# A change to a kernel

A Trainium2 kernel in raw Bass. Each change is traced through the code before it is run; then its result is given, and at the end why.

## The inputs

From the reference program:

~~~python
D_MODEL = 1024
BATCH = 1
SEQ = 512
DEPTH = 2
DEC_BATCH = 8
DEC_SEQ = 8
PAST_LEN = 256
PAGE_SIZE = 128
D_ATTN = D_MODEL // 2
ATTN_HEAD_DIM = 64
N_ATTN_HEADS = D_ATTN // ATTN_HEAD_DIM
ATTN_SCALE = ATTN_HEAD_DIM ** -0.5
D_REC = D_MODEL - D_ATTN
REC_EXPAND = 128
N_REC_HEADS = D_REC // REC_EXPAND
REC_DV = D_REC // N_REC_HEADS
REC_CHUNK = 64
D_FF = 4 * D_MODEL
DILATED_PATTERNS = ((128, 1), (512, 4), (2048, 16))
MAX_WINDOW = max(w for w, _ in DILATED_PATTERNS)
BAND_BLOCK = 128
NUM_BUCKETS = 32
MAX_DISTANCE = MAX_WINDOW
RMS_EPS = 1e-6
NEG_INF = -1e30
MIN_FORGET = 1e-30
IN_COLS = 4 * D_REC + 3 * D_ATTN
kernel_name = "hymba_hgrn2_dilated_swa_decoder_step"
_drawn_inputs = setup_inputs
def setup_inputs(seed: int = 0) -> dict:
    key = jax.random.key(seed)
    ks = jax.random.split(key, 18)
    f32 = jnp.float32
    nrm = lambda k, shape, scale: scale * jax.random.normal(k, shape, f32)
    win = min(MAX_WINDOW, PAST_LEN)
    return {
        "x_prompt": nrm(ks[0], (BATCH, SEQ, D_MODEL), 1.0),
        "x_sample": nrm(ks[1], (DEC_BATCH, DEC_SEQ, D_MODEL), 1.0),
        "state_hgrn": nrm(ks[2], (DEPTH, DEC_BATCH, N_REC_HEADS, REC_EXPAND, REC_DV), 0.5),
        "cache_k": nrm(ks[3], (DEPTH, DEC_BATCH, win, N_ATTN_HEADS, ATTN_HEAD_DIM), 1.0),
        "cache_v": nrm(ks[4], (DEPTH, DEC_BATCH, win, N_ATTN_HEADS, ATTN_HEAD_DIM), 1.0),
        "rel_bias": nrm(ks[5], (NUM_BUCKETS, N_ATTN_HEADS), 0.5),
        "lb_raw": nrm(ks[6], (DEPTH, D_REC), 0.5),
        "w_in": nrm(ks[7], (DEPTH, D_MODEL, IN_COLS), D_MODEL ** -0.5),
        "w_out": nrm(ks[8], (DEPTH, D_MODEL, D_MODEL), D_MODEL ** -0.5),
        "w_up": nrm(ks[9], (DEPTH, D_MODEL, D_FF), D_MODEL ** -0.5),
        "w_down": nrm(ks[10], (DEPTH, D_FF, D_MODEL), D_FF ** -0.5),
        "g_mix_pre": 1.0 + nrm(ks[11], (DEPTH, D_MODEL), 0.02),
        "g_mix_post": 1.0 + nrm(ks[12], (DEPTH, D_MODEL), 0.02),
        "g_mlp_pre": 1.0 + nrm(ks[13], (DEPTH, D_MODEL), 0.02),
        "g_mlp_post": 1.0 + nrm(ks[14], (DEPTH, D_MODEL), 0.02),
        "g_rec_out": 1.0 + nrm(ks[15], (DEPTH, D_REC), 0.02),
        "g_attn_out": 1.0 + nrm(ks[16], (DEPTH, D_ATTN), 0.02),
    }
def setup_inputs(seed=0):
    import zlib
    import numpy as np
    out = dict(_drawn_inputs(seed))
    spreads = {}
    factors = {'g_mix_post': 3.021,
     'g_mlp_pre': 3.179,
     'g_mlp_post': 9.603,
     'g_rec_out': 18.788,
     'g_attn_out': 10.838}
    for name, (base, spread) in spreads.items():
        noise = np.random.default_rng([zlib.crc32(name.encode()), seed]).standard_normal(out[name].shape)
        drawn = base * np.exp(spread * noise) if base else spread * noise
        out[name] = __import__('jax').numpy.asarray(drawn.astype(out[name].dtype))
    for name, factor in factors.items():
        out[name] = (out[name] * factor).astype(out[name].dtype)
    return out
~~~

## The kernel

This version passes the check below. Parts that the changes do not touch are left out, as marked.

~~~python
from collections import namedtuple
from contextlib import ExitStack
import numpy as np
import concourse.bass as bass
from concourse import mybir
F32 = mybir.dt.float32
F32R = mybir.dt.float32r
U8 = mybir.dt.uint8
ALU = mybir.AluOpType
ACT = mybir.ActivationFunctionType
AX = mybir.AxisListType
P = 128
DEPTH, D, FF = 2, 1024, 4096
TP, NB, TB = 512, 8, 8
TS = NB * TB
TT = TP + TS
KC = D // P
HR, HA, DH = 4, 8, 64
HP = HA // 2
# ... lines 20 to 31 left out
RING = 4
WIDE = (320, 256)
# ... lines 34 to 36 left out
Out = namedtuple("Out", "n l ph i kind h k tile loads last ev evn")
KINDS = ("F", "Q", "G", "I", "V", "QA", "K")
ORDER = (("F", "Q", "G", "QA", "K", "V", "I"), ("F", "Q", "G", "I", "QA", "K", "V"))
GEMM_BANKS = 2
AHEAD = 5
JB = ((4, 5, 6, 7), (0, 1, 2, 3))
# ... lines 43 to 48 stand in the diff
POST_AT = (18, 19, 21, 22, 24, 25)
SPREAD_BANKS = ((5, 6), (2, 7))
Q_ORDER = ((0, 1, 2, 3), (2, 3, 0, 1))
JOINT = (2, 3)
MIX = (0, 4, 1, 5, 2, 6, 3, 7)
HC = KC // 2
# ... lines 55 to 61 left out
BLOCK_AT = {E_A11: (0, 0), E_A22: (1, HC), E_A12: (0, HC), E_S3: (1, 0)}
SUM_AT = {E_S1: (2, 0), E_S2: (2, HC), E_S4: (3, 0)}
def phases():
    i_units = []
    for h in range(2):
        units = []
        for kind in ORDER[h]:
            o = KINDS.index(kind)
            if kind in ("I", "V"):
                for pair in range(2):
                    units.append(((4 * o + 2 * pair, 4 * o + 2 * pair + 1),
# ... lines 73 to 75 left out
        i_units.append(units)
    def o_units(h):
        return [((28 + k,), [("O", h, k, None)]) for k in range(KC)]
    def m_units(kind, q, halves):
        first = 36 + 16 * q + (8 if kind == "D" else 0)
# ... lines 81 to 83 left out
        ks = MIX if kind == "U" and q in JOINT else range(KC)
# ... lines 85 to 87 left out
    for name, kind, q, halves in (("U0A", "U", 0, (0,)), ("D0A", "D", 0, (0,))):
        seq.append((name, m_units(kind, q, halves)))
    u1 = m_units("U", 1, (0,))
    seq += [("U1A", u1[:U1_CUT]), ("OB", o_units(1)), ("U1A", u1[U1_CUT:])]
    for name, kind, q, halves in (("D1A", "D", 1, (0,)), ("U2", "U", 2, (0, 1)), ("D2", "J", 2, (0, 1)),
                                  ("U3", "U", 3, (0, 1)), ("D3", "J", 3, (0, 1)),
                                  ("U0B", "U", 0, (1,)), ("D0B", "D", 0, (1,)), ("U1B", "U", 1, (1,)), ("D1B", "D", 1, (1,))):
        seq.append((name, m_units(kind, q, halves)))
    return seq
def schedule():
    outs, loads, numbered, pairs, count = [], [], 0, 0, {"a": 0, "d": 0}
    for l in range(DEPTH):
        at = {}
        for ph, units in phases():
            for blocks, made in units:
                mine = tuple(range(len(loads), len(loads) + len(blocks)))
                loads += [l * BLOCKS + b for b in blocks]
                for j, (kind, h, k, tile) in enumerate(made):
                    if kind == "J":
                        outs.append(Out(-1, l, ph, at.get(ph, 0), kind, h, k, tile, mine, mine, "j", pairs))
# ... lines 108 to 114 stand in the diff
                                    mine if j == len(made) - 1 else (), ev, count[ev]))
                    at[ph] = at.get(ph, 0) + 1
    return outs, loads
def steps_at():
    at = {}
    def put(ph, i, *step):
        at.setdefault((ph, i), []).append(step)
# ... lines 122 to 274 left out
def norm_no(l, k, h):
    if k == 0:
        return h if l == 0 else 2 + 8 * (l - 1) + 5 + 2 * h
    return 2 + 8 * l + {1: 0, 2: 1, 3: 4}[k] + (1 if k == 3 and l == DEPTH - 1 else 2) * h
# ... lines 279 to 282 left out
    return o.kind == "U" and o.tile in JOINT
# ... lines 284 to 287 left out
def bank_of(o):
    return FIRST_BANKS[o.n] if o.n < len(FIRST_BANKS) else o.n % GEMM_BANKS
# ... lines 290 to 294 left out
def constants():
# ... lines 296 to 312 left out
    masks.append(left_of(1))
# ... lines 314 to 323 left out
class Steps:
# ... lines 325 to 329 left out
    def wait(self):
        self.eng.wait_ge(self.sem, self.n)
def build(nc, xT, w, par, lbr, relb, s0, kcT, vc, cst_d, msk_d, rel_d, yT, sp_o, kT_o, v_o, ss_o, rel_row, rel_scr):
    ctx = ExitStack()
    at = [1152]
    def place(name, shape, dt=F32, offset=None):
        size = int(np.prod(shape[1:])) * (1 if dt == U8 else 4)
        if offset is None:
            offset = at[0]
            at[0] += (size + 31) // 32 * 32
        return nc.alloc_sbuf_tensor_at(name, list(shape), dt, offset=offset)
    x = place("x", [P, KC, TT])
    raw = place("w_raw", [P, RING, KC, P])
    whi = place("w_high", [P, RING, KC, P], F32R)
    wlo = place("w_rest", [P, RING, KC, P], F32R)
    o_hh, o_hl, o_reg, o_key, o_vt, o_va = [], [], [], [], [], []
# ... lines 346 to 353 stand in the diff
            tiles.append(place(f"{name}{h}", shape, dt))
            if tiles is vt and h:
                at[0] += 4 * HP * TB
    o_f = at[0]
    at[0] += 4096
# ... lines 359 to 362 left out
    o_states = at[0]
# ... lines 364 to 378 left out
    prm = place("prm", [P, DEPTH, N_PAR])
    lb = place("lb", [P, DEPTH, HR])
    lbc = place("lbc", [P, 2, HR])
    lbi = place("lb_inv", [P, DEPTH, HR])
# ... lines 383 to 387 left out
    assert at[0] <= 229344, at[0]
# ... lines 389 to 396 left out
    def part(h, first):
        return o_reg[h] + 4 * WIDE[h] * first
    fz = [reg[h][:, 0:4, :] for h in range(2)]
    qq = [reg[h][:, 4:8, :] for h in range(2)]
    qa = [reg[h][:, 8:12, :] for h in range(2)]
    gg = [reg[h][:, 12:16, :] for h in range(2)]
    kb = [reg[h][:, 16:20, :] for h in range(2)]
# ... lines 404 to 411 stand in the diff
    t3_h = place("t3_high", [P, HC, n_a], F32R, offset=o_key[0])
    t3_l = place("t3_rest", [P, HC, n_a], F32R, offset=o_key[0] + 5120)
    t3_raw = place("t3_raw", [P, HC, n_a], offset=o_key[0] + 5120)
    t4_h = place("t4_high", [P, HC, n_a], F32R, offset=o_key[0] + 10240)
    t4_l = place("t4_rest", [P, HC, n_a], F32R, offset=o_key[1])
    t4_raw = place("t4_raw", [P, HC, n_a], offset=o_key[1])
    t2_hz = place("t2_high", [P, TS + HC * n_b], F32R, offset=o_key[1] + 5120)
    t2_l = place("t2_rest", [P, HC, n_b], F32R, offset=o_key[1] + 9472)
    t2_raw = place("t2_raw", [P, HC, n_b], offset=o_key[1] + 9472)
    ub = [place(f"u_b{e}", [P, 2, n_b], offset=o) for e, o in enumerate((o_key[0] + 15360, o_key[1] + 13568))]
    ua = place("u_a", [P, 2, 2, n_a], offset=o_states)
    s_tile = place("w_sums", [P, 3, HC, P], offset=o_states)
    t_parts = ((t4_h, t4_l, t4_raw, mix_a), (uh[1], ul[1], t1_raw, mix_b), (None, t2_l, t2_raw, mix_b), (t3_h, t3_l, t3_raw, mix_a))
    def t_high(i, c):
        return t2_hz[:, TS + n_b * c:TS + n_b * (c + 1)] if i == T2 else t_parts[i][0][:, c, t_parts[i][3]]
# ... lines 427 to 434 left out
    def entry_source(p, i):
        if i in SUM_AT and p % HC:
            return s_tile[:, sorted(SUM_AT).index(i)]
        slot, c = SUM_AT[i] if i in SUM_AT else BLOCK_AT[i]
        slot += 0 if i in SUM_AT else 2 * (p % 2)
        return raw[:, slot, c:c + HC, :]
    o_raw, o_sq, ao = fz, qq, qa
    kt = [place("k_tok0", [P, HR, 2, P], offset=part(1, 20)), place("k_tok1", [P, HR, 2, P], offset=part(0, 16))]
    a_sq = [place(f"att_sq{h}", [P, HP, WIDE[h]], offset=o_vt[h]) for h in range(2)]
    s_in = [place(f"s_in{a}", [P, NB, P], offset=o)
            for a, o in enumerate((o_f, o_hh[0], part(1, 12), part(1, 20)))]
    v_exp = place("v_exp", [P, NB, P], offset=o_hl[0])
    qx = [[place(f"q_mov{h}{g}", [P, 2, 3, WIDE[h] // 2], offset=part(1 - h, 20 - 4 * g)) for g in range(2)] for h in range(2)]
    kc = [place(f"kc{s}", [P, HP, PAST + TB], offset=o) for s, o in enumerate((part(0, 16), o_vt[1]))]
# ... lines 449 to 456 stand in the diff
    last_t = place("last_scaled", [P, KC, WIDE[1]], offset=part(0, 16))
    first_h = place("first_high", [P, KC, WIDE[0]], F32R, offset=part(0, 8))
    first_l = place("first_rest", [P, KC, WIDE[0]], F32R, offset=part(1, 0))
    first_x = place("first_x", [P, KC, WIDE[0]], offset=part(1, 10))
    rel_sb = place("rel_sb", [P, NREL], offset=o_key[1])
    rel_r = place("rel_r", [P, NREL], offset=o_vt[1])
    rel_l = place("rel_l", [P, HA], offset=o_vt[1] + 4 * NREL)
# ... lines 464 to 470 stand in the diff
             "qb", "s_done", "s_max", "p_exp", "p_t", "pt_there", "pv_done", "ao_there",
             "b_in00", "b_in01", "b_in10", "b_in11", "kc_in0", "kc_in1", "vc_in00", "vc_in01", "vc_in10", "vc_in11",
             "ss_done", "ss_max", "sp_exp", "sp_norm", "sp_t", "spt_there", "spv_done", "mo_set", "sel_done", "so_there",
             "a_sq", "a_den", "a_ms", "a_root", "a_inv", "a_spr", "a_scaled", "a_hi", "a_lo",
             "sq", "ssq", "n_ms", "n_root", "n_inv", "nap", "x_two", "h_hi", "h_even", "h_odd",
             "u_sq", "u_set", "j_sum", "j_hi", "j_lo", "j_done", "j_ev", "t_raw", "t_hi", "t_lo", "x_hi", "x_lo", "f_mul", "w_lo_0", "w_lo_1", "dv", "st_out", "k_out", "v_out", "y_out", "gained", "last_d", "w_hi_0"]
    S = {n: ctx.enter_context(nc.semaphore(n)) for n in names}
# ... lines 478 to 488 left out
    last_pair = {(o.l, o.k): o for o in outs if o.kind == "J" and o.tile == Q_ORDER[0][-1]}
    u_no, sq_no, split_u = {}, {}, []
    for o in outs:
        if o.kind == "U":
            u_no[o.l, o.h, o.k, o.tile] = len(u_no) + 1
            if not unsplit(o):
                sq_no[o.l, o.h, o.k, o.tile] = len(sq_no) + 1
                split_u.append(u_no[o.l, o.h, o.k, o.tile])
    made = {(o.l, o.kind, o.h, o.k, o.tile): o for o in outs}
    def evicted(l, kind, h, k, tile=None):
        o = made[l, kind, h, k, tile]
        return S["ev_" + o.ev], o.evn
# ... lines 501 to 510 left out
    def level_of(h, lv, g):
# ... lines 512 to 515 left out
        src = tot(h, lv - 1)
# ... lines 517 to 534 left out
    with nc.Block() as block:
        @block.sync
        def _(sp):
# ... lines 538 to 638 left out
            def k_store(l, h):
                sem, value = evicted(l, "K", h, HP - 1)
                sp.wait_ge(sem, value)
                c = slice(FIRST[h], FIRST[h] + WIDE[h])
                sp.dma_start(kT_o[l:l + 1, :, :, c].rearrange("o p j t -> p (o j) t"), key[h][:]).then_inc(S["k_out"], 16)
            def v_store(l, h):
                sem, value = evicted(l, "V", h, 1, len(TILES[h]) - 1)
# ... lines 646 to 675 left out
        def _(pool):
# ... lines 677 to 687 left out
            def lev(l, h, G, g):
                k = 2 * l + h
                for lv in ((1, 2), (3, 4), (5, 6), (7,))[G]:
                    if lv == 1:
                        if h and g == 0:
                            pool.wait_ge(S["s_out0"], 32 * l + 32)
                        pool.wait_ge(S["f_set"], 4 * k + 2 * g + 2)
# ... lines 695 to 717 left out
            def kc_own(l, p):
                if p:
                    pool.wait_ge(S["ss_done"], HP * l + p)
                else:
                    pool.wait_ge(S["k_t"], 4 * l + 2)
                    pool.wait_ge(*evicted(l, "K", 0, HP - 1))
                for s in range(2):
                    c = TB * (2 * p + s)
                    V.tensor_copy(kc[s][:, :, PAST:PAST + TB], key[0][:, :, c:c + TB]).then_inc(S["k_own"], 1)
# ... lines 727 to 743 left out
        def _(act):
            A = nc.scalar
            def high(v):
                act.wait_ge(S[f"w_in{v % RING}"], 16 * (v // RING + 1))
                A.activation(whi[:, v % RING], raw[:, v % RING], ACT.Copy).then_inc(S["w_hi"], 1)
            def half_high(p, i):
# ... lines 750 to 755 left out
                A.activation(half_block(whi, e), entry_source(p, i), ACT.Copy).then_inc(S["j_hi"], 1)
            def mix_high(l, q, c, which):
                n = HC * (len(JOINT) * l + JOINT.index(q)) + c
                for i in which:
                    act.wait_ge(S["t_raw"], 4 * n + T_SET[i])
                    A.activation(t_high(i, c), t_whole(i, c), ACT.Copy).then_inc(S["t_hi"], 1)
            def square(m, c, src, n):
                if c > 1:
                    act.wait_ge(S["ssq"], 7 * m + max(1, c - 2))
                elif m:
                    act.wait_ge(S["ssq"], 7 * m - 1 + c)
                A.activation(sqs[:, c % 2, 0:n], src, ACT.Square).then_inc(S["sq"], 1)
# ... lines 768 to 790 left out
            def pre(l, k, h, p):
# ... lines 792 to 797 left out
                for c in (2 * p, 2 * p + 1):
                    if (k, h) == (2, 0):
                        act.wait_ge(S["x_two"], 4 * (4 * l + h) + p + 1)
                        A.activation(hh[h][:, c, :], x[:, c, FIRST[h]:FIRST[h] + WIDE[h]], ACT.Copy, scale=gain[:, c:c + 1])\
                            .then_inc(S["h_hi"], 1)
                    else:
                        act.wait_ge(S["nap"], scaled_before(m) + c + 1)
                        A.activation(hh[h][:, c, :], (acc[h] if m else first_x)[:, c, :], ACT.Copy).then_inc(S["h_hi"], 1)
            uses = [(S["ev_a"], outs[0].evn), (S["ev_a"], outs[1].evn)]
            gates = [0]
            ups = [0]
            def evict(o):
                n = WIDE[o.h]
                src = ps[:, bank_of(o), 0:n]
                if o.kind == "U" and o.h == 0:
                    return
                act.wait_ge(S["blk"], o.n + 1)
                if o.kind == "F":
                    if o.n < N_FIRST:
                        act.wait_ge(S["f_mul"], o.n + 1)
                        src = tmp[:, o.n, 0:n]
                    A.activation(kb[o.h][:, o.k, :], src, ACT.Sigmoid, scale=-1.0)
                    A.activation(fz[o.h][:, o.k, :], src, ACT.Sigmoid).then_inc(S["ev_a"], 1)
                elif o.kind in ("Q", "G"):
# ... lines 822 to 824 left out
                    A.activation(tmp[:, s, 0:n], src, ACT.Sigmoid).then_inc(S["gate"], 1)
                    gates[0] += 1
                    uses[s] = (S["ev_d"], o.evn)
                elif o.kind == "U":
# ... lines 829 to 831 left out
                    A.activation(tmp[:, s, 0:n], src, ACT.Relu).then_inc(S["ev_a"], 1)
                elif o.kind in ("I", "V"):
                    if o.l and o.kind == "V" and o.k == 0 and o.tile == 0:
                        act.wait_ge(S["v_out"], 48 * o.l)
                    rows = TILES[o.h][o.tile][1]
# ... lines 837 to 851 stand in the diff
                    s = (gates[0] + ups[0]) % 2
                    ups[0] += 1
                    if unsplit(o):
                        uses[s] = (S["u_set"], u_no[o.l, 1, o.k, o.tile])
                        return
                    k = sq_no[o.l, o.h, o.k, o.tile] - 1
                    uses[s] = (S["u_sq"], k + 1)
                    act.wait_ge(S["ev_a" if o.h else "ev_d"], o.evn)
# ... lines 860 to 867 left out
                            act.wait_ge(S["k_out"], 32 * (o.l + 1))
                            act.wait_ge(S["v_out"], 48 * (o.l + 1))
                        A.activation(whole_u(o), tmp[:, s, 0:n], ACT.Square)
                    else:
                        A.activation(tmp[:, 2 + k % 2, 0:n], tmp[:, s, 0:n], ACT.Square)
# ... lines 873 to 882 stand in the diff
                free_for_queries(act, l, h, g)
                act.wait_ge(*evicted(l, "Q", h, 2 * g + 1))
                A.activation(qx[h][g][:, :, 0:2, :], qq[h][:, heads[g], :].rearrange("p a (t two) -> p a two t", two=2), ACT.Copy)\
                    .then_inc(S[f"qx_a{g}"], 1)
            def q_keep(l, h, G, g):
# ... lines 888 to 891 left out
                A.activation(moving(h, g, 0, cols, s), right(qq[h][:, heads[g], cols], s), ACT.Copy).then_inc(S[f"qx_a{g}"], 1)
            def q_low(l, h, G, g):
# ... lines 894 to 896 left out
                A.activation(moving(h, g, 1, cols, s), right(qq[h][:, heads[g], cols], s), ACT.Copy).then_inc(S[f"qx_a{g}"], 1)
            def k_t(l, h):
                for g in range(2):
                    act.wait_ge(S["k_t"], 4 * l + 2 * h + g + 1)
                    A.activation(kt[h][:, heads[g]], ps[:, 3 + g, :].rearrange("p (a c n) -> p a c n", a=2, c=2), ACT.Copy)\
                        .then_inc(S["k_there"], 1)
                    if g == 1 and h == 0:
                        A.activation(kts[:], ps[:, 2, 0:2 * P], ACT.Copy).then_inc(S["k_there"], 1)
            def v_t(l):
                act.wait_ge(S["v_t"], l + 1)
                A.activation(vt[0][TS:P, 2, 0:2 * P], ps[TS:P, 6, 0:2 * P], ACT.Copy).then_inc(S["v_there"], 1)
            def out(l, h):
                for g in range(2):
                    act.wait_ge(S["o_done"], 4 * l + 2 * h + g + 1)
                    src = ps[:, 3 + g, :].rearrange("p (a t) -> p a t", a=2)
                    A.activation(o_raw[h][:, heads[g], pro(h)], src, ACT.Copy)
                    A.activation(o_sq[h][:, heads[g], pro(h)], src, ACT.Square).then_inc(S["o_there"], 1)
            def s_rd(l, e):
                act.wait_ge(S["s_rd"], HR * l + e + 1)
                A.activation(s_tok[:], ps[:, 2, 256:512], ACT.Copy).then_inc(S["tok_there"], 1)
            def s_o(l, e):
                if e == HR - 1:
                    act.wait_ge(S["s_o"], HR * l + HR)
                    src = ps[:, 2, 0:256].rearrange("p (a t) -> p a t", a=HR)
                    A.activation(o_raw[0][:, :, 0:TS], src, ACT.Copy)
                    A.activation(o_sq[0][:, :, 0:TS], src, ACT.Square).then_inc(S["o_there"], 1)
# ... lines 923 to 928 left out
            def r_spr(l, h, g):
# ... lines 930 to 936 left out
                A.activation(hh[h][:, heads[g], :], o_sq[h][:, heads[g], :], ACT.Copy).then_inc(S["r_hi"], 1)
# ... lines 938 to 946 left out
            def pt_(l, h, u):
                n, k = unit(l, h, u), (2 * h + u % 2 + 1) * P
                act.wait_ge(S["p_t"], n + 1)
                if h == 0:
                    src = ps[:, 7, 0:2 * k].rearrange("p (s n) -> p s n", s=2)
                else:
                    src = ps[:, 3:5, 0:k]
                A.activation(pt[h][:, :, 0:k], src, ACT.Copy).then_inc(S["pt_there"], 1)
            def pv(l, h, u):
                n = unit(l, h, u)
                act.wait_ge(S["pv_done"], n + 1)
                src = ps[:, 2 if h == 0 else 7, 0:P]
                A.activation(ao[h][:, u // 2, pro(h, u % 2)], src, ACT.Copy).then_inc(S["ao_there"], 1)
# ... lines 960 to 963 left out
            def s_pt(l, p):
                act.wait_ge(S["sp_t"], HP * l + p + 1)
                A.activation(pts[:, 0:2 * P], ps[:, 6, 0:256], ACT.Copy)
                A.activation(pts[0:TS, 2 * P:3 * P], ps[0:TS, 6, 256:384], ACT.Copy).then_inc(S["spt_there"], 1)
# ... lines 968 to 982 left out
            def a_spr(l, h, g):
                k = 4 * l + 2 * h + g
                act.wait_ge(S["a_scaled"], 2 * k + 2)
                A.activation(hh[h][:, HR + 2 * g:HR + 2 * g + 2, :], a_sq[h][:, heads[g], :], ACT.Copy).then_inc(S["a_hi"], 1)
            def x_high(c):
# ... lines 988 to 990 left out
                A.activation(first_h[:, c, :], x[:, c, 0:WIDE[0]], ACT.Copy, scale=gain[:, c:c + 1]).then_inc(S["x_hi"], 1)
# ... lines 992 to 1022 left out
            def pair_squares(o):
                for k in (2 * o.k, 2 * o.k + 1):
                    act.wait_ge(S["j_ev"], EVICTS * o.evn + (EV_X2 if k % 2 == 0 else EV_Y_A))
                    square(norm_no(o.l, 3, 0), k, acc[0][:, k, :], WIDE[0])
# ... lines 1027 to 1042 left out
            for o in outs:
                if o.kind == "J":
                    pair(o)
                    steps(o, table)
                    continue
                if o.kind != "D":
# ... lines 1049 to 1051 left out
                if o.kind == "U":
# ... lines 1053 to 1055 left out
                for v in o.last:
                    if N_SOON <= v < n_loads - RING:
                        act.wait_ge(S["blk"], o.n + 1)
                        if v + RING in pair_of and v % RING == RING - 1:
                            continue
                        if v + RING in pair_of:
                            for e in (2 * (v % RING), 2 * (v % RING) + 1):
# ... lines 1063 to 1069 stand in the diff
        def _(pe):
            held = {}
            def take(*keys):
                for k in keys:
                    if k in held:
                        pe.wait_ge(*held[k])
            def gemm(o):
                h, n, bank = o.h, WIDE[o.h], bank_of(o)
                for v in o.loads:
                    name, value = lo_of[v]
                    if v:
                        pe.wait_ge(S[name], value)
                take(bank)
                hi, lo = (first_h, first_l) if o.n < N_FIRST else (uh[h], ul[h]) if o.kind == "D" else (hh[h], hl[h])
                slot = o.loads[0] % RING
# ... lines 1085 to 1090 stand in the diff
                            t0, rows = TILES[h][o.tile]
                            last = pe.matmul(ps[0:rows, bank, 0:256].rearrange("p (s n) -> p s n", s=2),
                                             xt[:, c, t0:t0 + rows], wt[:, slot:slot + 2, c, :], **flags)
                        else:
                            last = pe.matmul(ps[:, bank, 0:n], wt[:, slot, c, :], xt[:, c, :], **flags)
                last.then_inc(S["blk"], 1)
                held[bank] = (S["ev_" + o.ev], o.evn)
            def normed(o, c):
# ... lines 1099 to 1102 left out
                k = 2 if o.kind == "U" else 0
# ... lines 1104 to 1112 left out
            def pair(o):
# ... lines 1114 to 1116 left out
                work = ((bx, slice(0, n_a), lambda c: (uh[0][:, c, :], ul[0][:, c, :])),
                        (bz, slice(0, n_a), lambda c: (t4_h[:, c, :], t4_l[:, c, :])),
                        (bx, slice(0, n_a), lambda c: (uh[0][:, HC + c, :], ul[0][:, HC + c, :])),
                        (bv, slice(0, n_b), lambda c: (uh[1][:, c, :], ul[1][:, c, :])),
                        (by_, mix_a, lambda c: (t_high(T2, c), t2_l[:, c, :])),
                        (bv, slice(0, n_b), lambda c: (uh[1][:, HC + c, :], ul[1][:, HC + c, :])),
                        (by_, slice(0, n_a), lambda c: (t3_h[:, c, :], t3_l[:, c, :])))
                for i, (bank, cols, moving_of) in enumerate(work):
# ... lines 1125 to 1171 left out
            def lev(l, h, G, g):
                k = 2 * l + h
                if G == 0:
                    if l == 0:
                        pe.wait_ge(S["c_in"], 64)
                    pe.wait_ge(S["f_set"], 4 * k + 2 * g + 2)
# ... lines 1178 to 1284 left out
            def s_upd(l, q):
                i, half = q // 2, q % 2
# ... lines 1287 to 1324 left out
            def pt_(l, h, u):
# ... lines 1326 to 1328 left out
                for s in range(2):
                    for j in range(i + 1):
                        dst = ps[:, 7, (s * (i + 1) + j) * P:(s * (i + 1) + j + 1) * P] if h == 0 else \
# ... lines 1332 to 1336 left out
            def pv(l, h, u):
# ... lines 1338 to 1342 left out
                bank, c0 = (2 if h == 0 else 7), 0
# ... lines 1344 to 1390 left out
            def s_sel(l, p):
# ... lines 1392 to 1394 left out
                for s in range(2):
                    dst = ps[:, 7, 0:TS].rearrange("p (j s t) -> p j s t", j=HP, s=2)[:, :, s, :]
# ... lines 1397 to 1438 left out
        def _(dve):
            V = nc.vector
            own = Steps(dve, S["dv"])
# ... lines 1442 to 1445 left out
            def sums(p, which):
                for n in which:
                    s1, s2, s4, s3 = (entry_source(p, e) for e in (E_S1, E_S2, E_S4, E_S3))
                    a11, a12, a22 = (entry_source(p, e) for e in (E_A11, E_A12, E_A22))
                    if n == 0:
# ... lines 1451 to 1460 left out
                        V.tensor_tensor(s1, s3, a22, ALU.add).then_inc(S["j_sum"], 1)
                    elif n == 1:
                        dve.wait_ge(S["j_sum"], 4 * p + 1)
                        V.tensor_tensor(s2, s1, a11, ALU.add).then_inc(S["j_sum"], 1)
                    elif n == 2:
                        dve.wait_ge(S["j_sum"], 4 * p + 2)
                        V.tensor_tensor(s4, s2, a12, ALU.add).then_inc(S["j_sum"], 1)
                    else:
                        dve.wait_ge(S["j_sum"], 4 * p + 1)
                        V.tensor_tensor(s3, s3, a11, ALU.add).then_inc(S["j_sum"], 1)
# ... lines 1471 to 1481 left out
            def mix(o):
# ... lines 1483 to 1494 left out
                V.tensor_tensor(t_whole(T2, c), four, t_whole(T1, c), ALU.add).then_inc(S["t_raw"], 1)
# ... lines 1496 to 1504 left out
            def pair(o):
# ... lines 1506 to 1510 left out
                if o.k == 0:
                    if opens:
                        dve.wait_ge(S["ev_d"], made[o.l, "D", 0, KC - 1, JOINT[0] - 1].evn)
                    else:
                        dve.wait_ge(S["j_ev"], EVICTS * p)
                for i in range(PRODUCTS):
# ... lines 1517 to 1519 left out
                    if i == 0:
# ... lines 1521 to 1527 left out
                        else:
                            V.tensor_tensor(b1, b1, prompt, ALU.add).then_inc(S["j_ev"], 1)
# ... lines 1530 to 1535 left out
                    elif i == 1:
                        dve.wait_ge(S["j_ev"], done + 1)
                        V.tensor_tensor(a2, a2, ps[:, bz, 0:n_a], ALU.add).then_inc(S["j_ev"], 1)
                    elif i == 2:
                        V.tensor_tensor(a1, a1, ps[:, bx, 0:n_a], ALU.add).then_inc(S["j_ev"], 1)
                    elif i == 3:
                        dve.wait_ge(S["j_ev"], done + EV_X)
                        V.tensor_tensor(b2, b2, ps[:, bv, 0:n_b], ALU.subtract).then_inc(S["j_ev"], 1)
# ... lines 1544 to 1546 left out
                    elif i == 5:
                        dve.wait_ge(S["j_ev"], done + EV_Y)
                        V.tensor_tensor(b1, b1, ps[:, bv, 0:n_b], ALU.add).then_inc(S["j_ev"], 1)
                    elif i == 6:
                        dve.wait_ge(S["j_ev"], done + EV_V)
                        V.tensor_tensor(a2, a2, ps[:, by_, 0:n_a], ALU.add).then_inc(S["j_ev"], 1)
                        V.tensor_tensor(b2, b2, ps[:, by_, mix_a], ALU.add).then_inc(S["j_ev"], 1)
                    at = i - (3 if o.k == 0 else 1)
# ... lines 1555 to 1582 left out
            def post(l, k, h, p):
# ... lines 1584 to 1594 left out
                for c in (2 * p, 2 * p + 1):
                    V.scalar_tensor_tensor(acc[h][:, c, :], acc[h][:, c, :], gain[:, c:c + 1], every[:, 0:n],
# ... lines 1597 to 1599 left out
                V.tensor_tensor(x[:, two, cols], x[:, two, cols], acc[h][:, two, :], ALU.add).then_inc(S["x_two"], 1)
            def last(l, p):
                two, cols = slice(2 * p, 2 * p + 2), slice(FIRST[1], TT)
                if p == 0:
                    dve.wait_ge(S["n_inv"], norm_no(l, 3, 1) + 1)
# ... lines 1605 to 1608 left out
                V.tensor_tensor(x[:, two, cols], x[:, two, cols], last_t[:, two, :], ALU.add).then_inc(S["last_d"], 1)
            def pre(l, k, h, p):
                m, n = norm_no(l, k, h), WIDE[h]
                gain = prm[:, l, KC * k:KC * k + KC]
                cols = slice(FIRST[h], FIRST[h] + n)
                to = acc[h] if m else first_x
# ... lines 1615 to 1620 left out
                if p:
                    for c in (2 * p - 2, 2 * p - 1):
                        dve.wait_ge(S["h_hi"], 8 * (4 * l + k + h) + c + 1)
                        done = S["h_odd" if c % 2 else "h_even"]
                        if (k, h) == (2, 0):
                            V.scalar_tensor_tensor(hl[h][:, c, :], x[:, c, cols], gain[:, c:c + 1], hh[h][:, c, :].bitcast(F32),
                                                   ALU.mult, ALU.subtract).then_inc(done, 1)
                        else:
                            V.tensor_tensor(hl[h][:, c, :], to[:, c, :], hh[h][:, c, :].bitcast(F32), ALU.subtract)\
                                .then_inc(done, 1)
            def f_scaled(o):
                dve.wait_ge(S["blk"], o.n + 1)
# ... lines 1633 to 1641 stand in the diff
                        dve.wait_ge(S["s_out0"], 32 * o.l + 32)
                    dve.wait_ge(S["gate"], n_gate[0])
                    dst = (qq if o.kind == "Q" else gg)[o.h][:, o.k, :]
                    V.tensor_tensor(dst, src, tmp[:, gate_slot[o.n], 0:n], ALU.mult).then_inc(S["ev_d"], 1)
                elif o.kind == "U" and o.h == 0:
                    if o.k == 0 and o.tile == 0:
                        dve.wait_ge(S["n_inv"], norm_no(o.l, 2, o.h) + 1)
                    if slot_user[o.n]:
                        dve.wait_ge(*slot_user[o.n])
# ... lines 1651 to 1656 stand in the diff
                    at_q = Q_ORDER[o.h].index(o.tile)
                    if at_q and o.k == 0 and Q_ORDER[o.h][at_q - 1] in JOINT:
# ... lines 1659 to 1665 stand in the diff
            def after(o):
                n = WIDE[o.h]
                if o.kind == "F":
                    dve.wait_ge(S["ev_a"], o.evn)
                    if o.l == 0 and o.h == 0 and o.k == 0:
# ... lines 1671 to 1673 left out
                    own(V.tensor_scalar(f, f, one, lb[:, o.l, o.k:o.k + 1], ALU.mult, ALU.add))
                    V.tensor_scalar(k, k, one, None, ALU.mult)
                    own.wait()
                    V.tensor_scalar(f, f, MIN_FORGET, None, ALU.max).then_inc(S["f_set"], 1)
                elif o.kind == "U":
                    if unsplit(o):
# ... lines 1680 to 1682 left out
                        dve.wait_ge(S["ev_a"], o.evn)
# ... lines 1684 to 1697 left out
                    V.tensor_tensor(ul[o.h][:, o.k, :], whole, uh[o.h][:, o.k, :].bitcast(F32),
                                    ALU.subtract).then_inc(S["u_set"], 1)
                elif o.kind == "O" or (o.kind == "D" and o.tile == Q_ORDER[o.h][-1]):
                    m = norm_no(o.l, 1 if o.kind == "O" else 3, o.h)
# ... lines 1702 to 1712 left out
            def lower():
                dve.wait_ge(S["lb_exp"], 1)
                own(V.tensor_tensor(lbc[:, 0, :], lb[:, 0, :], lb[:, 1, :], ALU.add))
                own.wait()
                own(V.reciprocal(lbc[:, 1, :], lbc[:, 0, :]))
                own.wait()
                own(V.tensor_tensor(lb[:], lb[:], lbc[:, 1:2, :].broadcast_to([P, DEPTH, HR]), ALU.mult))
                own.wait()
                own(V.tensor_tensor(lbc[:, 0, :], lb[:, 0, :], lb[:, 1, :], ALU.add))
                own.wait()
                own(V.tensor_tensor(lb[:, 1, :], lbc[:, 0, :], lb[:, 0, :], ALU.subtract))
                own.wait()
                own(V.memset(lb[:, 0, :], 0.0))
                own.wait()
                own(V.tensor_scalar(lbi[:], lb[:], -1.0, 1.0, ALU.mult, ALU.add))
                own.wait()
# ... lines 1729 to 1732 left out
            def q_odd(l, h, G, g):
                free_for_queries(dve, l, h, g)
                dve.wait_ge(*evicted(l, "Q", h, 2 * g + 1))
                dve.wait_ge(S["f_set"], 4 * (2 * l + h) + 2 * g + 2)
# ... lines 1737 to 1752 left out
            def lev(l, h, G, g):
# ... lines 1754 to 1791 left out
                if G == 0:
# ... lines 1793 to 1807 left out
                    own.wait()
# ... lines 1809 to 1815 left out
                own.wait()
                own(fill(1, 3 * G - 1, 2 * s))
                own.wait()
                fill(2, 3 * G, 2 * s).then_inc(S[f"sc_set{g}"], 1)
            def upd(l, h):
                for a in range(HR):
# ... lines 1822 to 1826 left out
                    for c in range(2):
                        t = 2 * h + c
                        src = ps[:, 3 + g, o0 + c * P:o0 + c * P + P]
                        if t == 0:
                            ins = V.tensor_copy(states[:, a, 0, :], src)
                        else:
                            if c:
                                own.wait()
# ... lines 1835 to 1842 left out
            def s_upd(l, q):
                i, half = q // 2, q % 2
# ... lines 1845 to 1849 left out
                for m, a in enumerate((i, i + 2)):
# ... lines 1851 to 1853 left out
                    V.tensor_tensor(s, s, ps[:, 3 + m, :].rearrange("p (b v) -> p b v", b=4), ALU.add).then_inc(S["s_new"], 1)
# ... lines 1855 to 1871 left out
            def q_big(l, p):
# ... lines 1873 to 1875 left out
                dve.wait_ge(*evicted(l, "QA", 0, HP - 1))
                if n < 2:
                    dve.wait_ge(S["one_set"], 5)
                for e in range(2):
                    r = slice(DH * e, DH * e + DH)
                    for s in range(2):
                        dst = qbig[r, p % 2, s, :, 16 * s + TB * e:16 * s + TB * e + TB]
# ... lines 1883 to 1899 left out
            def s_sc(l, p):
# ... lines 1901 to 1904 left out
                V.tensor_tensor(ps_s[:, 0:PAST], ps[:, 5, 0:PAST], ts_cache[:], ALU.add).then_inc(S["ss_max"], 1)
# ... lines 1906 to 1913 left out
            def s_div(l, p):
# ... lines 1915 to 1917 left out
                own.wait()
# ... lines 1919 to 1960 left out
            V.tensor_tensor(wlo[:, 1], raw[:, 1], whi[:, 1].bitcast(F32), ALU.subtract).then_inc(S["w_lo_1"], 1)
# ... lines 1962 to 1966 left out
            V.tensor_tensor(lb[:], lb[:], lbc[:, 0:1, :].broadcast_to([P, DEPTH, HR]), ALU.subtract).then_inc(S["lb_set"], 1)
# ... lines 1968 to 2062 left out
~~~

## The check

Each version is built for the chip and then run in the instruction-level simulator with its race detector on. The run must end, and the outputs must be finite and agree with the reference within bounds. A version can fail by a data race, a semaphore race, a deadlock, NaN or inf, wrong values, a read of memory that it has not written, or a refusal by the build. The simulator fills memory that was never written with NaN and refuses most reads of bytes that still belong to an earlier tile.

## Change 1, to the kernel above

~~~diff
--- before.py
+++ after.py
@@ -43,6 +43,7 @@
 FIRST_BANKS = (0, 1, 3, 4, 2, 7)
 N_FIRST = 4
 N_SOON = 3
+PAIRED = ("QA", "K", "O", "D")
 EVICT = {"F": "a", "Q": "d", "I": "a", "V": "a", "QA": "a", "K": "a", "G": "d", "O": "a", "U": "d", "D": "d"}
 IB_CUT = 18
 U1_CUT = 2
@@ -108,7 +109,7 @@
                         pairs += 1
                         at[ph] = at.get(ph, 0) + 1
                         continue
-                    ev = "a" if kind == "U" and h else EVICT[kind]
+                    ev = "a" if kind == "U" and h else "d" if kind in PAIRED and h else EVICT[kind]
                     count[ev] += 1
                     numbered += 1
                     outs.append(Out(numbered - 1, l, ph, at.get(ph, 0), kind, h, k, tile, mine,
@@ -346,8 +347,13 @@
     hh, hl, reg, key, vt, va = [], [], [], [], [], []
     for h in range(2):
         n = WIDE[h]
-        for tiles, starts, name, shape, dt in ((hh, o_hh, "h_high", [P, KC, n], F32R), (hl, o_hl, "h_rest", [P, KC, n], F32R),
-                                               (reg, o_reg, "reg", [P, 24, n], F32), (key, o_key, "key", [P, HP, n], F32),
+        if h:
+            o_pair = at[0]
+            h_pair = place("h_pair", [P, KC, 2, n], F32R)
+            hh.append(h_pair[:, :, 0, :])
+            hl.append(h_pair[:, :, 1, :])
+        split = () if h else ((hh, o_hh, "h_high", [P, KC, n], F32R), (hl, o_hl, "h_rest", [P, KC, n], F32R))
+        for tiles, starts, name, shape, dt in (*split, (reg, o_reg, "reg", [P, 24, n], F32), (key, o_key, "key", [P, HP, n], F32),
                                                (vt, o_vt, "v_tok", [P, 3 - h, 512], F32),
                                                (va, o_va, "va_tok", [P, 3 - h, 512], F32)):
             starts.append(at[0])
@@ -404,8 +410,9 @@
     sc = [place(f"sc{h}", [P, HR, 256], offset=part(h, 20)) for h in range(2)]
     scs = place("scs", [P, HR // 2, TS], offset=part(0, 20) + 4096)
     acc = [reg[h][:, 0:8, :] for h in range(2)]
-    uh = [place(f"u_high{h}", [P, KC, WIDE[h]], F32R, offset=part(h, 8)) for h in range(2)]
-    ul = [place(f"u_rest{h}", [P, KC, WIDE[h]], F32R, offset=part(h, 16)) for h in range(2)]
+    u_pair = place("u_pair", [P, KC, 2, WIDE[1]], F32R, offset=part(1, 8))
+    uh = [place("u_high", [P, KC, WIDE[0]], F32R, offset=part(0, 8)), u_pair[:, :, 0, :]]
+    ul = [place("u_rest", [P, KC, WIDE[0]], F32R, offset=part(0, 16)), u_pair[:, :, 1, :]]
     n_a, n_b = WIDE
     mix_a, mix_b = slice(TS, n_a), slice(0, n_b)
     t1_raw = place("t1_raw", [P, HC, n_b], offset=part(1, 16))
@@ -449,8 +456,8 @@
     vcs = [[place(f"vc{i}{s}", [P, 2, 512], offset=o) for s, o in enumerate(two)]
            for i, two in enumerate(((o_hh[0] + 16 * WIDE[0], o_hl[0] + 16 * WIDE[0]), (o_va[1], part(1, 8))))]
     mo = [place(f"mo{i}", [P, 2, P], offset=o_key[1] + 2048 * i) for i in range(2)]
-    prob = [place("prob0", [P, 2, 256], offset=o_key[1]), place("prob1", [P, 2, 512], offset=o_hh[1] + 4096)]
-    pt = [place("prob_t0", [P, 2, 256], offset=o_key[1] + 2048), place("prob_t1", [P, 2, 512], offset=o_hl[1] + 4096)]
+    prob = [place("prob0", [P, 2, 256], offset=o_key[1]), place("prob1", [P, 2, 512], offset=o_pair + 8192)]
+    pt = [place("prob_t0", [P, 2, 256], offset=o_key[1] + 2048), place("prob_t1", [P, 2, 512], offset=o_pair + 12288)]
     bias = [[place(f"bias0_{s}", [P, 2, 256], offset=o_va[1] + 2048 * s) for s in range(2)],
             [place(f"bias1_{s}", [P, 2, 512], offset=o) for s, o in enumerate((o_vt[0], o_f))]]
     last_g = place("last_gained", [P, KC, WIDE[1]], offset=part(0, 8))
@@ -464,7 +471,7 @@
     ps = ctx.enter_context(nc.psum_tensor("ps", [P, 8, 512], F32))
     names = ["x_part0", "x_part1", "x_part2", "x_part3", "x_in1", "c_in", "l_in", "p_in", "one_set", "lb_set", "lb_exp", "rel_mm", "rel_cp", "row_in", "tab_in",
              "ts_in", "w_in0", "w_in1", "w_in2", "w_in3", "w_hi", "w_lo_p", "w_lo_d", "blk", "ev_a", "ev_d",
-             "f_set", "gate", "lv0", "lv1", "q_up0", "q_up1", "k_up0", "k_up1", "t_up0", "t_up1", "sc_set0", "sc_set1",
+             "f_set", "gate", "half", "lv0", "lv1", "q_up0", "q_up1", "k_up0", "k_up1", "t_up0", "t_up1", "sc_set0", "sc_set1",
              "qx_a0", "qx_a1", "qx_d0", "qx_d1", "k_t", "k_there", "u_done", "st_done", "o_done", "o_there",
              "v_wide", "su_done", "s_dec", "s_new", "s0_in0", "s0_in1", "s0_in2", "s0_in3", "s_out0", "s_out1", "v_t", "v_there", "k_own", "own_done", "s_rd", "tok_there", "s_o",
              "r_ms", "r_root", "r_inv", "r_spr", "r_mul", "r_scaled", "r_hi", "r_lo",
@@ -837,15 +844,16 @@
                     dst = (vt if o.kind == "I" else va)[o.h]
                     A.activation(dst[0:rows, o.tile, 256 * o.k:256 * o.k + 256], ps[0:rows, bank_of(o), 0:256],
                                  ACT.Copy).then_inc(S["ev_a"], 1)
-                elif o.kind == "QA":
-                    A.activation(qa[o.h][:, o.k, :], src, ACT.Copy).then_inc(S["ev_a"], 1)
-                elif o.kind == "K":
-                    if o.l and o.k == 0:
+                elif o.kind in ("QA", "K", "O"):
+                    if o.kind == "K" and o.l and o.k == 0:
                         act.wait_ge(S["k_out"], 32 * o.l)
-                    A.activation(key[o.h][:, o.k, :], src, ACT.Copy).then_inc(S["ev_a"], 1)
-                elif o.kind == "O":
-                    square(norm_no(o.l, 1, o.h), o.k, src, n)
-                    A.activation(acc[o.h][:, o.k, :], src, ACT.Copy).then_inc(S["ev_a"], 1)
+                    dst = {"QA": qa, "K": key, "O": acc}[o.kind][o.h][:, o.k, :]
+                    if o.h:
+                        A.activation(dst, ps[:, bank_of(o), n:2 * n], ACT.Copy).then_inc(S["half"], 1)
+                    else:
+                        if o.kind == "O":
+                            square(norm_no(o.l, 1, o.h), o.k, src, n)
+                        A.activation(dst, src, ACT.Copy).then_inc(S["ev_a"], 1)
             def after(o):
                 n = WIDE[o.h]
                 if o.kind == "U":
@@ -873,10 +881,10 @@
                     if mixed_u(o) and o.h == 0:
                         A.activation((t3_h if o.k < HC else t4_h)[:, o.k % HC, 0:TS], tmp[:, s, 0:TS], ACT.Square)
                     A.activation(uh[o.h][:, o.k, :], tmp[:, s, 0:n], ACT.Square).then_inc(S["u_sq"], 1)
-                elif o.kind == "D" and o.tile == Q_ORDER[o.h][-1]:
+                elif (o.kind == "D" and o.tile == Q_ORDER[o.h][-1]) or (o.kind == "O" and o.h):
                     act.wait_ge(S["ev_d"], o.evn)
-                    square(norm_no(o.l, 3, o.h), o.k, acc[o.h][:, o.k, :], n)
-                    if o.h and o.l == DEPTH - 1:
+                    square(norm_no(o.l, 3 if o.kind == "D" else 1, o.h), o.k, acc[o.h][:, o.k, :], n)
+                    if o.kind == "D" and o.h and o.l == DEPTH - 1:
                         A.activation(last_g[:, o.k, :], acc[1][:, o.k, :], ACT.Copy, scale=prm[:, o.l, 3 * KC + o.k:3 * KC + o.k + 1])\
                             .then_inc(S["gained"], 1)
             def q_odd(l, h, G, g):
@@ -1063,7 +1071,7 @@
                                 half_high(pair_of[v + RING] // HC * HC + e // PRODUCTS, e % PRODUCTS)
                         else:
                             high(v + RING)
-                if o.kind == "D":
+                if o.kind in ("D", "O"):
                     after(o)
                 steps(o, table)
         @block.tensor
@@ -1085,6 +1093,17 @@
                 for c in range(KC):
                     if (o.ph, o.i) in ready:
                         ready[o.ph, o.i](o, c)
+                    if h and o.kind in PAIRED:
+                        both = u_pair if o.kind == "D" else h_pair
+                        if c < KC - 1:
+                            pe.matmul(ps[:, bank, :].rearrange("p (s n) -> p s n", s=2), whi[:, slot, c, :], both[:, c, :, :],
+                                      start=(c == 0), stop=False)
+                            pe.matmul(ps[:, bank, 0:n], wlo[:, slot, c, :], hi[:, c, :], start=False, stop=False)
+                        else:
+                            pe.matmul(ps[:, bank, 0:n], wlo[:, slot, c, :], hi[:, c, :], start=False, stop=False)
+                            last = pe.matmul(ps[:, bank, :].rearrange("p (s n) -> p s n", s=2), whi[:, slot, c, :],
+                                             both[:, c, :, :], start=False, stop=True)
+                        continue
                     for i, (wt, xt) in enumerate(((wlo, hi), (whi, lo), (whi, hi))):
                         flags = dict(start=(c == 0 and i == 0), stop=(c == KC - 1 and i == 2))
                         if o.kind in ("I", "V"):
@@ -1633,9 +1652,11 @@
                 V.tensor_tensor(tmp[:, o.n, 0:WIDE[0]], ps[:, bank_of(o), 0:WIDE[0]], every[:, 0:WIDE[0]], ALU.mult)\
                     .then_inc(S["f_mul"], 1)
             n_gate = [0]
+            n_half = [0]
             def evict(o):
                 n = WIDE[o.h]
                 src = ps[:, bank_of(o), 0:n]
+                low = ps[:, bank_of(o), n:2 * n] if o.h and o.kind in PAIRED else None
                 if o.kind in ("Q", "G"):
                     n_gate[0] += 1
                     if o.kind == "G" and o.h and o.k == 0:
@@ -1651,6 +1672,12 @@
                     dve.wait_ge(S["blk"], o.n + 1)
                     V.scalar_tensor_tensor(tmp[:, gate_slot[o.n], 0:n], src, 0.0, every_u[:, 0:n], ALU.max, ALU.mult)\
                         .then_inc(S["ev_d"], 1)
+                elif o.kind in ("QA", "K", "O"):
+                    if o.h:
+                        n_half[0] += 1
+                        dve.wait_ge(S["half"], n_half[0])
+                        dst = {"QA": qa, "K": key, "O": acc}[o.kind][1][:, o.k, :]
+                        V.tensor_tensor(dst, dst, src, ALU.add).then_inc(S["ev_d"], 1)
                 elif o.kind == "D":
                     dve.wait_ge(S["blk"], o.n + 1)
                     dst = acc[o.h][:, o.k, :]
@@ -1659,7 +1686,11 @@
                         dve.wait_ge(S["j_ev"], EVICTS * HC * len(JOINT) * (o.l + 1))
                     elif at_q and o.k == 0:
                         dve.wait_ge(S["ev_d"], made[o.l, "D", o.h, KC - 1, Q_ORDER[o.h][at_q - 1]].evn)
-                    if at_q == 0:
+                    if o.h:
+                        own(V.tensor_tensor(dst, dst, low, ALU.add))
+                        own.wait()
+                        V.tensor_tensor(dst, dst, src, ALU.add).then_inc(S["ev_d"], 1)
+                    elif at_q == 0:
                         V.tensor_copy(dst, src).then_inc(S["ev_d"], 1)
                     else:
                         V.tensor_tensor(dst, dst, src, ALU.add).then_inc(S["ev_d"], 1)
~~~

### Trace

1. The hunks in order.
- `PAIRED = ("QA","K","O","D")`. In `schedule()` these kinds take `ev="d"` when h=1.
- `h_pair [P,KC,2,256]` F32R replaces `hh[1]`/`hl[1]`, as views with the high/rest axis inside each chunk.
- `u_pair [P,KC,2,256]` at `part(1,8)` replaces `uh[1]` (was at `part(1,8)`) and `ul[1]` (was at `part(1,16)`).
- `prob1`/`prob_t1` are now placed at `o_pair+8192` and `+12288`.
- Semaphore `half` is new.
- ACT `evict`: QA/K/O with h=1 copy columns 256:512 and increment `half`. ACT `after` now squares O for h=1, and `after` is called for O.
- PE: paired kinds with h=1 issue a 512-column matmul over both views, plus a 256-column one.
- DVE `evict`: QA/K/O with h=1 add columns 0:256. D with h=1 adds low, then src.

2. Schedule. Does anything still wait on `ev_a` for h=1 QA/K/O? `evicted()` returns `S["ev_"+o.ev], o.evn`, and PE's `held[bank]` uses `o.ev`, so the printed users follow the change. `count[ev]` numbers both streams consistently. Closed.

3. Space. `h_pair` is 8·2·256·4 = 16384 B. The old pair was 8192+8192, so there is no growth. `o_hh[1]` and `o_hl[1]` no longer exist. Printed uses are `o_hh[0]`, `o_hl[0]` and the changed prob lines. Chunks 0-3 of `h_pair` are bytes 0..8191. `prob1` (4096 B) takes 8192..12287 and `prob_t1` takes 12288..16383, which are chunks 4-7. `r_hi` writes `hh[1][:, heads[g]]`, chunks 0-3, and is disjoint from them.

4. PE accumulation. For c=0, the `whi` × both matmul with start=True writes [P,2,256] = 512 fp32, exactly one 2 KiB bank. The Trainium skill's PSUM page says `first_mm` clears the bank's bits and then overwrites, so both halves are initialised. The `wlo` × hi matmul without start adds to 0:256. For c=1..6 both matmuls add. At c=7, `wlo` × hi is followed by the 512-wide one with stop=True. Columns 0:256 hold whi·hi+wlo·hi and columns 256:512 hold whi·lo. Their sum equals the former three products. 512 moving columns is within the limit.

5. QA/K/O hand-off, h=1. ACT waits `blk ≥ o.n+1`, copies the upper half into dst and increments `half`. DVE waits `half ≥ n_half`, with n_half counting the same outputs in the same order, and adds the lower half, then increments `ev_d`. The two bank reads are ordered by `half`. PE reuses the bank after `ev_d`. ACT's `after` waits `ev_d`, which needs only an earlier ACT copy, so there is no cycle. K keeps its `k_out` wait ahead of the first write. No fault here.

6. D, h=1: does the lost `tensor_copy` for `at_q == 0` accumulate on stale data? `Q_ORDER[1]=(2,3,0,1)` and tiles 2, 3 are JOINT, issued as kind J. Plain D with h=1 occurs only in D0B and D1B, at_q 2 and 3, so the copy was never taken for h=1. D0B k=0 waits `j_ev`. `own.wait()` lies between the two adds, and `ev_d` comes after both reads of the bank.

7. Layout of `u_pair`. With base B=`part(1,8)`, `uh[1]` chunk c is at B+2048c and `ul[1]` chunk c is at B+2048c+1024. The whole is 16384 B, up to `part(1,24)`, so the outer extent is unchanged. What else is placed inside it during the U/D phases? The unchanged line `t1_raw = place("t1_raw", [P, HC, n_b], offset=part(1, 16))` is at B+8192. HC=4 and n_b=256, so t1_raw[c] is at B+8192+1024c.

8. Before the change, B+8192+1024c was `ul[1]` chunk c, the rest part of the same entry. The other entries show that pattern: `t3_l` and `t3_raw` share one offset, as do `t4_l`/`t4_raw` and `t2_l`/`t2_raw`. After the change:
- t1_raw[0] at B+8192 = `uh[1]` chunk 4.
- t1_raw[1] at B+9216 = `ul[1]` chunk 4.
- t1_raw[2] at B+10240 = `uh[1]` chunk 5.
- t1_raw[3] at B+11264 = `ul[1]` chunk 5.

9. Are chunks 4 and 5 live then? `pair` on PE lists `(bv, ..., lambda c: (uh[1][:, HC + c, :], ul[1][:, HC + c, :]))`, so c=0 and 1 read chunks 4 and 5 of both views for each pair. `t_parts` names `(uh[1], ul[1], t1_raw, mix_b)`, so the T1 entry's raw value is t1_raw while its high and rest go to chunks 0-3. Both sets are needed in the same joint product.

10. Trips, tile 2, MIX = 0,4,1,5,2,6,3,7.
- k=0: the whole value for h=1 goes towards t1_raw[0]; the bodies of `whole_u` and `t_whole` are left out, but `t_parts` gives the buffer.
- k=4: ACT's `A.activation(uh[o.h][:, o.k, :], tmp..., ACT.Square)` overwrites B+8192, destroying t1_raw[0] if T1 is not yet consumed. In any case `mix` forms T2 with `t_whole(T1, c)` using the fourth block.
- k=1: t1_raw[1] lands on `ul[1]` chunk 4.
- k=5: `uh[1]` chunk 5 is written at B+10240 and `ul[1]` chunk 5 at B+11264.
- k=2: t1_raw[2] lands on `uh[1]` chunk 5, already final, before D2 reads it.
- k=3: t1_raw[3] lands on `ul[1]` chunk 5.

The joint product in `bv` therefore multiplies wrong activations on every schedule. Tile 3 and layer 1 repeat it.

11. Is this reported as a race instead? For unsplit outputs ACT sets `uses[s] = (S["u_set"], ...)` and returns, so DVE makes the whole value. With two slots alternating over k0h0, k0h1, k4h0, k4h1, ACT's fill for k4h1 reuses k0h1's slot and waits its `u_set`; the chunk 4 write likely follows t1_raw[0]. DVE's rest for k=5 waits on ACT's square, and t1_raw[2] follows on DVE. PE's reads come later, behind the split semaphores. The colliding accesses appear ordered where lines are printed. Mix placement is left out, so an unordered pair remains possible.

12. Uninitialised reads: the overlapped bytes are all written and finite, so neither NaN nor an unwritten read follows. The names are allocated at fixed overlapping offsets already, so the build has no visible ground to object.

13. Weighing. The paired GEMM, `half` and the prob placements hold. The certain fault is `t1_raw` left at `part(1,16)` under an interleaved `u_pair`, so raw T1 values and chunks 4-5 of the split activations destroy each other, mostly in semaphore order. The forecast is finite outputs with wrong joint products; a race report is the lesser alternative.

Verdict before the run: it gives wrong values (chance of passing: 4 in 100).

### Result

The version read memory that it had not written, or went out of bounds.

~~~text
RuntimeError: Attempt to read data for sbuf tensor t1_raw_108 (id: 65) accessed memory that's potentially conflicting with
  - u_pair_105 (line 341, 
~~~

## Trying a fix

Steps 7 and 8 already found the fault. The message, cut after "(line 341,", says a read of `t1_raw_108` met bytes of `u_pair_105`; by the addresses in step 8, `t1_raw` lies on chunks 4 and 5 of the pair. `t1_raw` must follow `ul[1]` chunks 0 to 3, with their 2048-byte step.

~~~diff
--- before.py
+++ after.py
@@ -416,5 +416,5 @@
     n_a, n_b = WIDE
     mix_a, mix_b = slice(TS, n_a), slice(0, n_b)
-    t1_raw = place("t1_raw", [P, HC, n_b], offset=part(1, 16))
+    t1_raw = place("t1_raw", [P, HC, 2, n_b], offset=part(1, 8))[:, :, 1, :]
     t3_h = place("t3_high", [P, HC, n_a], F32R, offset=o_key[0])
     t3_l = place("t3_rest", [P, HC, n_a], F32R, offset=o_key[0] + 5120)
~~~

The view puts `t1_raw` chunk c at `part(1, 8)` plus 2048c + 1024, exactly under `ul[1]` chunk c, as before the change. The high halves and chunks 4 to 7 are untouched, and the space total stays. A left-out line may need a tile rather than a view, and D0B and D1B with the paired product have probably not run yet, but their printed waits look complete. A pass is likely. Chance of passing: 85 in 100.

The patched version passed the check.

The pass confirms that moving `t1_raw` alone clears the refused read, and that no second fault stood behind it in this check; the patched version was not run on a chip. The patch cures the fault and gives up no part of the change: the paired products and the interleaved tiles stay. The forecast's remarks on a left-out line and on D0B and D1B not having run were guesses; the message gives no phase. Nor does its printed part name chunks 4 and 5: those come from the addresses in step 8.

## Why change 1 failed

The deciding rule is the check's own: the simulator refuses most reads of bytes that now belong to another tile. Before the change each chunk of `t1_raw` shared bytes, within the split pair, only with the rest part of its own entry, so nothing else that the joint pair needs lay there. By the code's addresses, T1 values and chunks 4-5 would overwrite each other on a chip too; the body of `t_whole` is left out, so this takes the buffer from `t_parts`.

The trace in hindsight. Steps 7 to 9 hold. Step 12 fell short: "the overlapped bytes are all written and finite, so neither NaN nor an unwritten read follows". That may be true, but it tested only for unwritten bytes. The stated check also "refuses most reads of bytes that still belong to an earlier tile", and `t1_raw` and `u_pair` are separate `place` names, so here a read through one name after a write through the other is stopped before any output is compared. Step 13 carried the omission into the forecast of wrong values.

The patched version also shows how to keep the pairing that step 8 described: an alias that is to stay on the same chunks of a merged buffer has to take the stride of the interleaved tile as well as the right start.

To carry over. When two buffers are merged into an interleaved one, recompute every alias placed at the old offsets; and when an alias collides under a different tile name, expect this simulator to refuse the read before wrong values can reach an output.
